# A change to a kernel

A Trainium2 kernel in raw Bass for eight cores. Each change is traced through the code before it is run; then its result is given, and at the end why.

## The inputs

From the reference program:

~~~python
D_MODEL = 2048
BATCH = 4
SEQ = 2048
DEPTH = 1
PLE_DIM = 256
EPS = 1e-6
NEG = -1e30
POOL_WIDTH = D_MODEL // 2
POOL_WINDOWS = (2, 4, 8, 16)
POOL_GROUPS = len(POOL_WINDOWS)
POOL_GROUP_DIM = POOL_WIDTH // POOL_GROUPS
HEAD_DIM = 128
N_HEADS = (D_MODEL // 2) // HEAD_DIM
N_KV_GROUPS = 2
HEADS_PER_GROUP = N_HEADS // N_KV_GROUPS
NSA_WIDTH = N_HEADS * HEAD_DIM
KV_WIDTH = N_KV_GROUPS * HEAD_DIM
N_BRANCH = 3
IN_WIDTH = POOL_WIDTH + NSA_WIDTH + 6 * KV_WIDTH + N_HEADS * N_BRANCH
ATTN_SCALE = HEAD_DIM ** -0.5
CMP_BLOCK = 32
CMP_STRIDE = 16
CMP_HIDDEN = 128
SEL_BLOCK = 64
N_SELECT = 16
SEL_QCHUNK = 32
WINDOW = 512
WIN_QBLOCK = 128
ROPE_THETA = 500000.0
ROPE_DIM = HEAD_DIM // 4
D_FF = -(-8 * D_MODEL // (3 * 256)) * 256
kernel_name = "hymba_pool_nsa_swiglu_ple"
def setup_inputs(seed: int = 0) -> dict:
    key = jax.random.key(seed)
    ks = jax.random.split(key, 24)
    f32 = jnp.float32
    L = DEPTH
    def nrm(k, shape, scale):
        return jax.random.normal(k, shape, f32) * scale
    def gain(k, shape):
        return 1.0 + 0.02 * jax.random.normal(k, shape, f32)
    return {
        'x': jax.random.normal(ks[0], (BATCH, SEQ, D_MODEL), f32),
        'p': jax.random.normal(ks[1], (DEPTH, BATCH, SEQ, PLE_DIM), f32),
        'in_norm_g': gain(ks[2], (L, D_MODEL)),
        'w_in': nrm(ks[3], (L, D_MODEL, IN_WIDTH), D_MODEL ** -0.5),
        'pool_w': nrm(ks[4], (L, POOL_GROUPS, POOL_GROUP_DIM, POOL_GROUP_DIM), POOL_GROUP_DIM ** -0.5),
        'pool_scale': gain(ks[5], (L, POOL_WIDTH)),
        'cmp_k_pe': nrm(ks[6], (L, CMP_BLOCK, HEAD_DIM), 0.02),
        'cmp_k_w1': nrm(ks[7], (L, CMP_BLOCK * HEAD_DIM, CMP_HIDDEN), (CMP_BLOCK * HEAD_DIM) ** -0.5),
        'cmp_k_w2': nrm(ks[8], (L, CMP_HIDDEN, HEAD_DIM), CMP_HIDDEN ** -0.5),
        'cmp_v_pe': nrm(ks[9], (L, CMP_BLOCK, HEAD_DIM), 0.02),
        'cmp_v_w1': nrm(ks[10], (L, CMP_BLOCK * HEAD_DIM, CMP_HIDDEN), (CMP_BLOCK * HEAD_DIM) ** -0.5),
        'cmp_v_w2': nrm(ks[11], (L, CMP_HIDDEN, HEAD_DIM), CMP_HIDDEN ** -0.5),
        'w_out': nrm(ks[12], (L, D_MODEL, D_MODEL), D_MODEL ** -0.5),
        'ffn_norm_g': gain(ks[13], (L, D_MODEL)),
        'w_gate': nrm(ks[14], (L, D_MODEL, D_FF), D_MODEL ** -0.5),
        'w_up': nrm(ks[15], (L, D_MODEL, D_FF), D_MODEL ** -0.5),
        'w_down': nrm(ks[16], (L, D_FF, D_MODEL), D_FF ** -0.5),
        'ple_norm_g': gain(ks[17], (L, D_MODEL)),
        'w_ple_gate': nrm(ks[18], (L, D_MODEL, D_MODEL), D_MODEL ** -0.5),
        'w_ple_proj': nrm(ks[19], (L, PLE_DIM, D_MODEL), PLE_DIM ** -0.5),
        'final_norm_g': gain(ks[20], (D_MODEL,)),
    }
~~~

## The kernel

This version passes the check below. Parts that the changes do not touch are left out, as marked.

~~~python
import numpy as np
from contextlib import ExitStack
import concourse.bass as bass
import concourse.mybir as mybir
from concourse.bass_utils import run_bass_kernel_spmd
F32 = mybir.dt.float32
BF16 = mybir.dt.bfloat16
AF = mybir.ActivationFunctionType
ALU = mybir.AluOpType
BIG = 1.0e30
SCALE = 128.0 ** -0.5
ARENA_BYTES = 212000
X_ORDER = [0, 1, 4, 6, 12, 2, 3, 5, 7, 13, 14, 15, 8, 9, 10, 11]
NQ_FF = [(0, 12), (12, 22), (22, 34), (34, 44)]
class Signal:
    def __init__(self, sem, counts, counted):
        self.sem = sem
        self.counts = counts
        self.counted = counted
        self.n = 0
    def up(self, point):
        self.n += 1
        self.counts[point] = self.n
        return self.sem, 1
    def landed(self, point):
        self.n += 16
        self.counts[point] = self.n
        return self.sem, 16
    def at(self, point):
        return self.sem, self.counts[point] if self.counted else 1
class Arena:
    def __init__(self, nc, nbytes):
        self.nbytes = nbytes
        self.t = nc.alloc_sbuf_tensor("arena", [128, nbytes // 4], F32)
# ... lines 35 to 51 left out
    def __init__(self, arena, start, end, name=""):
        self.a = arena
        self.p = start
        self.end = end
        self.name = name
    def take(self, shape, dtype=F32, parts=128):
        n = int(np.prod(shape)) * (2 if dtype == BF16 else 4)
        n = (n + 31) // 32 * 32
        off = self.p
        self.p += n
        assert self.p <= self.end, ("carver overflow", self.name, self.p, self.end)
        return self.a.view(off, shape, dtype, parts)
def plan_projection():
    plan = []
# ... lines 66 to 69 left out
    def bank(group, b=None):
        if b is None:
            b = turn[0] % 5
            turn[0] += 1
        before = tenant.get(b)
        tenant[b] = group
        return b, before
    def outer(kind, lts, banks, dcs):
        plan.append(("mm", kind, tuple(lts), tuple(banks), tuple(dcs)))
    def ev_a(kind, lt, b):
        sl = None
        if kind != 1:
            sl = stages[0] % 2
            stages[0] += 1
        plan.append(("eva", kind, lt, b, sl, stages[0] - 1))
        return sl, stages[0] - 1
    def ev_b(kind, lt, sl, nth):
        if kind != 1:
            plan.append(("evb", kind, lt, sl, nth))
    def step(new=None):
        done = None
        if begun:
            kind, lt, b = begun.pop(0)
            done = (kind, lt) + ev_a(kind, lt, b)
        if moved:
            ev_b(*moved.pop(0))
        if done is not None:
            moved.append(done)
        if new is not None:
            begun.append(new)
    def proj(kind, lt, extra=()):
        b, before = bank((kind, lt))
        outer(kind, (lt,), ((b, before),), range(16))
        step((kind, lt, b))
        plan.extend(extra)
    t4 = (0, 1, 2, 3)
    b0 = [bank((0, lt), lt) for lt in t4]
# ... lines 107 to 127 left out
    def prep(ch, j):
        if ch < 4 and (ch, j) not in prepared:
            prepared.add((ch, j))
            return [("prep", ch, j)]
        return []
    for ch in (1, 2, 3):
        lts = [4 * ch + i for i in range(4)]
        banks = [bank((0, lt)) for lt in lts]
        for j in range(8):
            plan.extend(prep(ch, j))
            if ch == 1 and j < 2:
                ev_b(*e[2 + j])
# ... lines 140 to 146 left out
        plan.append(("stat1", ch))
        begun.extend((0, lt, bb[0]) for lt, bb in zip(lts, banks))
        step()
        outer(1, lts[0:1], (b,), range(6, 16))
        step((1, lts[0], b[0]))
        plan.extend(prep(ch + 1, 0))
        spread = {2: ([("diag", 0)], [("bcast", 0), ("diag", 1)], [("bcast", 1)]),
                  3: ([("diag", 2)], [("bcast", 2), ("diag", 3)], [("bcast", 3)])}.get(ch, ([], [], []))
        proj(1, lts[1], spread[0])
        plan.extend(prep(ch + 1, 1))
        proj(1, lts[2], prep(ch + 1, 2) + spread[1])
        step()
# ... lines 159 to 168 left out
        b, before = bank((5, i))
# ... lines 170 to 177 left out
FRATE = 80.0 / 150.0
AHEAD = 3
def plan_attention():
    steps = []
    extra = []
    for oi in range(16):
# ... lines 184 to 187 left out
        at = {}
        if oi + 1 < 16:
# ... lines 190 to 192 left out
            for k, f in enumerate(nxt):
                at.setdefault((0, min(6, 3 + ot), min(6, 3 + ot), 8, ntot - 3)[k], []).append(f)
        n = 0
        for br in (1, 2):
# ... lines 197 to 213 left out
    plan = []
# ... lines 215 to 217 left out
    def pour():
# ... lines 219 to 222 left out
        elif f[0] == "u1":
            plan.append(f)
            plan.extend(late)
            late[:] = [("fin", f[1])]
        else:
            plan.extend(late)
            late[:] = []
            plan.append(f + (held6[0],))
            held6[0] = f
    def on7(what):
        plan.append(what + (held7[0],))
        held7[0] = what
# ... lines 235 to 238 left out
    for i in range(len(steps) + AHEAD):
# ... lines 240 to 251 left out
        if credit >= 1.0 and len(fill) > 1:
            pour()
            credit -= 1.0
        if len(fill) <= 1 and not loaded:
            plan.append(("wo",))
            loaded = True
        j = i - AHEAD
        if j >= 0:
# ... lines 260 to 274 left out
def plan_rest(end_of_attention):
    plan = []
    later = []
    count = {"n": 0, "sq": 0, "mid": 0, "norm": 0, "gu": 0, "dn": 0, "ss": 0, "gs": 0, "out": 0}
    def take(key):
        count[key] += 1
        return count[key] - 1
    def square(first):
        if first is None:
            return None
        return (take("sq"), "last" if first == "last" else "first" if first else take("mid"))
    def nsum(pc):
        return lambda: plan.append(("ns", take("norm"), pc))
    def nscale(pc, gi, out=False):
        def f():
            k = count["norm"] - 1
            base = None
            if out:
                base = count["out"]
                count["out"] += 16
            plan.append(("nb", k, pc))
            later.extend(("nx", k, pc, gi, m, base) for m in range(16))
        return f
    def flush():
        plan.extend(later)
        del later[:]
    def blocks(todo, hooks, rate=2):
        for i, f in enumerate(todo):
            f()
            plan.extend(later[:rate])
            del later[:rate]
            for h in hooks.get(i, ()):
                h()
    def o_block(q, mm, t):
        def f():
            m = X_ORDER[q * 4 + mm]
            plan.append(("o", take("n"), q, mm, m, t, square("last" if q == 3 and mm == 3 else q == 0 and mm == 0)))
        return f
    order = [(0, 0), (0, 1), (1, 0), (1, 1), (2, 0), (3, 0), (2, 1), (3, 1)]
    blocks([o_block(q, mm, t) for (q, t) in order for mm in range(4)],
           {0: [lambda: plan.extend([end_of_attention, ("hres",)])], 24: [nsum(0)], 26: [nscale(0, 0)]}, 4)
    flush()
    gu_last = {}
    dn_last = {}
    def g_block(g, half, ci, t):
        def f():
            n = take("n")
            take("n")
            gu_last[g] = n
            plan.append(("g", n, g, half, ci, t, take("ss")))
        return f
    def load_gu(g):
        plan.append(("ldg", g, gu_last.get(g - 2)))
    def load_dn(fq, mq):
        k = take("dn")
        plan.append(("ldd", k, fq, mq, dn_last.get(k - 2)))
        return k
    def d_block(k, fq, mq, mm, t, sq):
        def f():
            n = take("n")
            dn_last[k] = n
            c0, c1 = NQ_FF[fq]
            plan.append(("d", n, k, mm, mq * 4 + mm, t, c1 - c0, square(sq(mq * 4 + mm))))
        return f
    for fq, (c0, c1) in enumerate(NQ_FF):
        grps = list(range(c0 // 2, c1 // 2))
        ks = []
        if fq == 0:
            load_gu(1)
            ks = [load_dn(0, 0), load_dn(0, 1)]
            blocks([g_block(g, half, g * 2 + half, t) for t in range(2) for g in range(2) for half in range(2)],
                   {0: [nsum(1)], 1: [nscale(1, 0)]}, 8)
            grps = grps[2:]
        for g in grps:
            load_gu(g)
            if not ks and g == grps[1]:
                ks = [load_dn(fq, 0), load_dn(fq, 1)]
            blocks([g_block(g, half, g * 2 + half - c0, t) for half in range(2) for t in range(2)], {})
        if fq < 3:
            for mq in range(4):
                if mq >= 2:
                    ks.append(load_dn(fq, mq))
                blocks([d_block(ks[mq], fq, mq, mm, t, lambda m: None) for t in range(2) for mm in range(4)], {})
        else:
            last = lambda m: "last" if m == 15 else m == 0
            plan.append(("ldx", gu_last[20]))
            plan.append(("pg", 0, gu_last[21]))
            blocks([d_block(ks[0], 3, 0, mm, t, last) for t in range(2) for mm in range(4)], {})
            k3 = load_dn(3, 3)
            ks += ["x", k3]
            blocks([d_block(ks[mq], 3, mq, mm, t, last) for t in range(2) for mq in (1, 2, 3) for mm in range(4)],
                   {12: [nsum(0)], 14: [nscale(0, 1)]}, 2)
            flush()
            plan.append(("pg", 1, dn_last["x"]))
    plan.append(("pg", 2, dn_last[k3]))
    plan.append(("pg", 3, dn_last[k3]))
    def f_block(q, mm, pc):
        def f():
            n = take("n")
            take("n")
            m = q * 4 + mm
            plan.append(("f", n, q, mm, m, pc, take("gs"), square("last" if m == 15 else m == 0)))
        return f
    blocks([f_block(q, mm, 0) for q in range(4) for mm in range(4)] + [f_block(q, mm, 1) for q in (0, 1) for mm in range(4)],
           {0: [nsum(1)], 2: [nscale(1, 1)], 16: [nsum(0)]}, 2)
    flush()
    nscale(0, 2, True)()
    plan.extend(("gain0", i) for i in range(16 - NPZ, 16))
    hooks = {i: [lambda i=i: plan.append(("gain", i))] for i in range(NPG)}
    hooks[9] = [nsum(2)]
    hooks[11] = [nscale(2, 2, True)]
    blocks([f_block(q, mm, pc) for pc in (2, 3) for q in (2, 3) for mm in range(4)], hooks, 2)
    plan.append(("root",))
    plan.extend(later[:1])
    del later[:1]
    nsum(3)()
    plan.extend(later[:2])
    del later[:2]
    plan.append(("nbl", count["norm"] - 1, take("n")))
    flush()
    plan.append(("tail",))
    return plan
NPG = 6
NPZ = 6
GRP = [(0, 2), (2, 4), (4, NPG), (NPG, 9), (9, 12), (12, 14), (14, 16)]
PIECES = {0: (0, 0, 512), 1: (1, 0, 512), 2: (1, 0, 256), 3: (1, 256, 512)}
NOT_ = 14
def emit(counts, counted):
    nc = bass.Bass("TRN2", target_bir_lowering=False)
    def din(name, shape):
        return nc.dram_tensor(name, list(shape), F32, kind="ExternalInput").ap()
    xin_d = din("xin", [32, 128, 1024])
    xT_d = din("xT", [16, 128, 1024])
    pT_d = din("pT", [128, 2048])
    gcol_d = din("gcol", [128, 64])
    wU_d = din("wU", [8, 128, 16 * 128])
    wB_d = din("wB", [5, 128, 16 * 512])
    wG_d = din("wG", [128, 16 * 24])
    poolw_d = din("poolw", [128, 4 * 2 * 256])
    pscale_d = din("pscale", [128, 8])
    w1k_d = din("w1k", [128, 32 * 128])
    w1v_d = din("w1v", [128, 32 * 128])
    w2k_d = din("w2k", [128, 128])
    w2v_d = din("w2v", [128, 128])
    pek_d = din("pekT", [128, 32])
    pev_d = din("pevT", [128, 32])
    wout_d = din("wout", [4, 128, 16 * 512])
    wg_d = din("wgate", [22, 128, 16 * 256])
    wu_d = din("wup", [22, 128, 16 * 256])
    wd_d = din("wdown", [16, 128, 12 * 512])
    wpg_d = din("wpg", [4, 128, 16 * 512])
    wpp_d = din("wpp", [4, 128, 2 * 512])
    c_cos_d = din("c_cos", [128, 16 * 32])
    c_sin_d = din("c_sin", [128, 16 * 32])
    c_cvalid_d = din("c_cvalid", [128, 1024])
    c_overlap_d = din("c_overlap", [128, 32])
# ... lines 431 to 435 left out
    out_d = nc.dram_tensor("out", [16, 128, 1024], F32, kind="ExternalOutput").ap()
    st = ExitStack()
    A = Arena(nc, ARENA_BYTES)
    ps = [st.enter_context(nc.psum_tensor(f"ps{i}", [128, 512], F32)) for i in range(8)]
    psb = [p[:].bitcast(BF16) for p in ps]
    def signal(name):
        return Signal(st.enter_context(nc.semaphore(name)), counts.setdefault(name, {}), counted)
    def flat(ap):
        return ap.rearrange("p a b -> p (a b)")
    CONST_END = 26624
    CC = Carver(A, 0, CONST_END, "const")
# ... lines 447 to 459 left out
    GF_OFF = CC.p
# ... lines 461 to 474 left out
    PC = Carver(A, CONST_END, ARENA_BYTES, "persist")
    Q_OFF = PC.p
    qT = PC.take([2, 8, 4, 128], BF16)
    K_OFF = PC.p
    kall = PC.take([8, 2048], BF16)
    v1 = PC.take([4, 16, 132], BF16)
    YMIX_OFF = PC.p
# ... lines 482 to 486 left out
    SLOT = {"A": T0 + 65536, "B": YMIX_OFF + 16384, "C": Q_OFF}
    END0 = T0 + 65536 + 16384
    xs = [A.view(YMIX_OFF + 4096 * i, [2, 512]) for i in range(4)]
    TK = Carver(A, K_OFF, K_OFF + 16384, "prep")
# ... lines 491 to 494 left out
    EC = Carver(A, END0, ARENA_BYTES, "end")
# ... lines 496 to 498 left out
    GFC = Carver(A, GF_OFF, GF_OFF + 8192, "gfc")
    rstdB = GFC.take([8, 144])
    hid = GFC.take([3, 256])
    SMC = Carver(A, CC.p, CONST_END, "small")
# ... lines 503 to 512 left out
    AC = Carver(A, K_OFF + 16384, K_OFF + 32768, "attn")
# ... lines 514 to 518 left out
    PT = [A.view(END0 + 1024 * i, [4, 128], BF16) for i in range(4)]
    HID_OFF = GF_OFF + 4608
# ... lines 521 to 528 left out
    D_END = CONST_END + 65536
# ... lines 530 to 537 left out
    TMP = Carver(A, 768, 12288, "tmp")
# ... lines 539 to 542 left out
    GF = Carver(A, GF_OFF, GF_OFF + 8192, "gf")
# ... lines 544 to 550 left out
    bcS = A.view(T0 + 16384, [256], F32)
    bcZ = A.view(T0 + 16384 + 1024, [512], F32)
    l_gcol, l_tri, l_idf, l_cos, l_sin, l_invc, l_psc, l_vb, l_selb, l_cval, l_E = (
        signal("l_" + n) for n in "gcol tri idf cos sin invc psc vb selb cval E".split())
# ... lines 555 to 573 left out
    pe_s, pe_c1, pe_pv, pe_yt, pe_neg, pe_u, pe_yp = (signal("pe_" + n) for n in "s c1 pv yt neg u yp".split())
    pe_blk, pe_ns, pe_nb = (signal("pe_" + n) for n in "blk ns nb".split())
    a_sq, a_xg, a_ev, a_rt, a_bc, a_cb, a_hid, a_z, a_gate = (signal("a_" + n) for n in "sq xg ev rt bc cb hid z gate".split())
    a_exp, a_yp, a_sq2, a_ns, a_sg, a_gain, a_bcS = (signal("a_" + n) for n in "exp yp sq2 ns sg gain bcS".split())
    a_gz, a_bcZ, p_nz = signal("a_gz"), signal("a_bcZ"), signal("p_nz")
    v_xg, v_acc, v_st, v_rsc, v_dg, v_rt, v_rope, v_ev, v_co = (signal("v_" + n) for n in "xg acc st rsc dg rt rope ev co".split())
    v_rs, v_o1, v_o2, v_c1, v_top, v_sel, v_neg, v_yt, v_u, v_fin = (signal("v_" + n) for n in "rs o1 o2 c1 top sel neg yt u fin".split())
    v_add, v_mul, v_nr, v_nd, v_nx, v_fm, v_og = (signal("v_" + n) for n in "add mul nr nd nx fm og".split())
# ... lines 582 to 585 left out
    def sync(s):
        def load_x(n):
            s.dma_start(out=flat(xs[n % 4]), in_=xin_d[n]).then_inc(*l_xs[n % 4].landed(n))
# ... lines 589 to 591 left out
        for step in P1:
# ... lines 593 to 607 left out
        def load_h(m):
            s.dma_start(out=flat(hres[m]), in_=xT_d[m]).then_inc(*l_h[m].landed("h"))
        score_of = {}
        value_of = {}
        for step in P2:
# ... lines 613 to 632 left out
        for step in P3:
            if step[0] == "hres":
# ... lines 635 to 637 left out
                for m in X_ORDER[12:]:
                    load_h(m)
            elif step[0] == "nx" and step[5] is not None:
                _, k, pc, gi, m, base = step
                t, c0, c1 = PIECES[pc]
                b = (base + m) % NOT_
                if pc == 0 and m >= 16 - NPZ:
                    s.wait_ge(*p_nz.at(m))
                else:
                    s.wait_ge(*v_nx.at((k, m)))
                s.dma_start(out=out_d[m][:, t * 512 + c0:t * 512 + c1], in_=outt[b][:, 0:c1 - c0]).then_inc(*d_out[b].landed(("o", base + m)))
            elif step[0] == "tail":
                for gi, (m0, m1) in enumerate(GRP):
                    if m0 < NPG:
                        continue
                    s.wait_ge(*v_og.at(m1 - 1))
# ... lines 654 to 659 left out
    def gpsimd(p):
        p.memset(ones_f, 1.0).then_inc(*p_one.up(0))
        p.memset(nstt[:, 7, :], 1e-6).then_inc(*p_one.up(1))
        def load_w(slot, key):
            w, src = {"A": wA, "B": wB, "C": wC}[slot], wB_d[key]
            for u in range(4):
                p.dma_start(out=flat(w[:, 4 * u:4 * u + 4, :]), in_=src[:, 2048 * u:2048 * (u + 1)]).then_inc(*l_w[slot, u].landed(key))
# ... lines 667 to 691 left out
        for step in P1:
# ... lines 693 to 708 left out
        def load_u(c):
            p.dma_start(out=flat(Uc[c % 4]), in_=wU_d[c]).then_inc(*l_wU[c % 4].landed(c))
# ... lines 711 to 713 left out
        for step in P2:
# ... lines 715 to 740 left out
        def load_gu(g):
            i = (g % 2) * 2
            p.dma_start(out=flat(wgu[i]), in_=wg_d[g]).then_inc(*l_gu[i].landed(g))
            p.dma_start(out=flat(wgu[i + 1]), in_=wu_d[g]).then_inc(*l_gu[i + 1].landed(g))
# ... lines 745 to 749 left out
        for step in P3:
            if step[0] in ("o", "d", "f"):
                how = step[-1]
                if how is not None and how[1] not in ("first", "last"):
                    pc = step[5]
                    t, c0, c1 = PIECES[pc]
                    k = how[1]
                    a_ = acc[t][:, c0:c1]
                    p.wait_ge(*a_sq2.at(how[0]))
                    if added is not None:
                        p.wait_ge(*p_acc.at(added))
                    added = k
                    p.tensor_tensor(out=a_, in0=a_, in1=sq[k % 2][:, 0:c1 - c0], op=ALU.add).then_inc(*p_acc.up(k))
            elif step[0] == "ldg":
                g, blk = step[1:]
                if g == 1:
                    p.wait_ge(*pe_blk.at(31))
                elif blk is not None:
                    p.wait_ge(*pe_blk.at(blk + 1))
                load_gu(g)
            elif step[0] == "ldd":
                k, fq, mq, blk = step[1:]
                if blk is not None:
                    p.wait_ge(*pe_blk.at(blk))
                p.dma_start(out=flat(wdn[k % 2]), in_=wd_d[fq * 4 + mq]).then_inc(*l_dn[k % 2].landed(k))
# ... lines 775 to 777 left out
            elif step[0] == "pg":
# ... lines 779 to 781 left out
                p.dma_start(out=flat(wpp[q]), in_=wpp_d[q]).then_inc(*l_pp[q].landed("pp"))
            elif step[0] == "nx" and step[2] == 0 and step[5] is not None and step[4] >= 16 - NPZ:
                m = step[4]
                b = (step[5] + m) % NOT_
                p.wait_ge(*a_gz.at(m))
                if step[5] + m >= NOT_:
                    p.wait_ge(*d_out[b].at(("o", step[5] + m - NOT_)))
                p.tensor_tensor(out=outt[b], in0=hres[m][:, 0, :], in1=bcZ, op=ALU.mult).then_inc(*p_nz.up(m))
            elif step[0] == "tail":
                p.wait_ge(*a_bcS.at(0))
                for m in range(NPG):
                    p.tensor_tensor(out=og[:, m], in0=hres[m][:, 1, 256:512], in1=bcS, op=ALU.mult).then_inc(*p_og.up(m))
    def scalar(a):
        def square_x(n):
            k = n % 2
            a.wait_ge(*l_xs[n % 4].at(n))
            if n % 8 == 0:
                if n:
                    a.wait_ge(*v_acc.at(("F", n // 8 - 1)))
                a.activation(out=acc2, in_=xs[n % 4], func=AF.Square).then_inc(*a_sq.up(n))
            else:
                if n > 2:
                    a.wait_ge(*v_acc.at(n - 2 if (n - 2) % 8 else n - 4))
                a.activation(out=sqb[k], in_=xs[n % 4], func=AF.Square).then_inc(*a_sq.up(n))
        for step in P1:
            if step[0] == "prep":
# ... lines 808 to 811 left out
                if n == 0:
                    a.wait_ge(*l_gcol.at(0))
                a.activation(out=xg[:, d, ch * 512:(ch + 1) * 512], in_=xs[n % 4][:, 1, :], func=AF.Copy, scale=gcol[:, 3, d:d + 1]).then_inc(*a_xg.up(n))
            elif step[0] == "stat1":
                ch = step[1]
                a.wait_ge(*v_st.at(ch))
                a.activation(out=stt0[:, ch, 4:8], in_=stt0[:, ch, 0:4], func=AF.Sqrt).then_inc(*a_rt.up(ch))
            elif step[0] == "bcast":
                ch = step[1]
                a.wait_ge(*pe_bc.at(ch))
                a.activation(out=rstdB[:, 2 * ch:2 * ch + 2, :], in_=ps[7][:, 0:288].rearrange("p (a b) -> p a b", a=2), func=AF.Copy).then_inc(*a_bc.up(ch))
            elif step[0] == "eva":
                _, kind, lt, b, sl, nth = step
# ... lines 825 to 827 left out
                if kind == 1:
                    if lt == 0:
                        a.wait_ge(*p_v1.at(0))
                    a.activation(out=v1[:, :, lt, 0:128], in_=p4, func=AF.Copy, scale=rsc[:, lt:lt + 1]).then_inc(*a_ev.up((kind, lt)))
                else:
                    if nth >= 2:
                        a.wait_ge(*pe_tr.at(nth - 2))
                    a.activation(out=stage[sl], in_=p4, func=AF.Copy, scale=rsc[:, lt:lt + 1]).then_inc(*a_ev.up((kind, lt)))
            elif step[0] == "bias":
                kv = step[1]
                a.wait_ge(*pe_cb.at(kv))
                a.activation(out=cbias[:, kv, 0:1], in_=ps[7][:, 508 + kv:509 + kv], func=AF.Copy).then_inc(*a_cb.up(kv))
            elif step[0] == "hid" and step[2] == 1:
                kv = step[1]
# ... lines 842 to 844 left out
                else:
                    a.wait_ge(*p_gelu.at((0, 1)))
                a.activation(out=x_, in_=ps[7][:, 0:254], func=AF.Identity, bias=cbias[:, kv, 0:1]).then_inc(*a_hid.up((kv, 0)))
                a.wait_ge(*a_hid.at((kv, 0)))
                a.activation(out=y_, in_=x_, func=AF.Square, scale=0.044715 ** 0.5).then_inc(*a_hid.up((kv, 1)))
            elif step[0] == "gelu":
                kv = step[1]
                a.wait_ge(*p_y.at((kv, 1)))
                a.activation(out=z_, in_=y_, func=AF.Sigmoid, scale=1.5957691216057308).then_inc(*a_z.up(kv))
            elif step[0] == "gate":
                _, i, b, before = step
                lt = 2 * i + 1
                a.wait_ge(*pe_grp.at((5, i)))
                a.activation(out=gsig[:, i, :], in_=ps[b][:, 0:24], func=AF.Sigmoid, scale=rsc[:, lt:lt + 1]).then_inc(*a_gate.up(i))
            elif step[0] == "c0":
                a.wait_ge(*pe_s.at(("c", 0)))
                a.activation(out=PTc[0].rearrange("p r t -> p (r t)"), in_=ps[7][:], func=AF.Exp, scale=SCALE).then_inc(*a_exp.up(("c", 0)))
        for step in P2:
            if step[0] == "c0":
                _, oi, k = step
                a.wait_ge(*pe_s.at(k))
                if oi >= 2:
                    a.wait_ge(*pe_c1.at((oi - 2, 3)))
                a.activation(out=PTc[oi % 2].rearrange("p r t -> p (r t)"), in_=ps[k % 2][:], func=AF.Exp, scale=SCALE).then_inc(*a_exp.up(k))
            elif step[0] == "A":
                _, i, k, oi, br, kt, si, nst = step
                first = kt == 0 and not (br == 1 and oi % 8 >= 4)
                a.wait_ge(*pe_s.at(k))
                if i >= 4:
                    a.wait_ge(*pe_pv.at(i - 4))
                if first:
                    if i < 2:
                        a.wait_ge(*l_vb.at(0))
                    a.activation(out=PT[i % 4].rearrange("p r t -> p (r t)"), in_=ps[k % 2][:], func=AF.Exp, scale=SCALE, bias=vb[:, 0:1]).then_inc(*a_exp.up(k))
                else:
                    a.activation(out=PT[i % 4].rearrange("p r t -> p (r t)"), in_=ps[k % 2][:], func=AF.Exp, scale=SCALE).then_inc(*a_exp.up(k))
            elif step[0] == "yp":
                m = step[1]
# ... lines 883 to 886 left out
                for dch in range(2):
                    ch = gi * 2 + dch
                    a.activation(out=ymixT[:, ch, q * 256:(q + 1) * 256], in_=ps[6][:, dch * 256:(dch + 1) * 256], func=AF.Copy, scale=pscale[:, ch:ch + 1]).then_inc(*a_yp.up((m, dch)))
        def square(how, n, m, pc):
            if how is None:
                return
            t, c0, c1 = PIECES[pc]
            h = hres[m][:, t, c0:c1]
            a.wait_ge(*v_add.at(n))
            if how[1] == "last":
                dst = sqL[:, 0:c1 - c0]
            elif how[1] == "first":
                dst = acc[t][:, c0:c1]
            else:
                k = how[1]
                dst = sq[k % 2][:, 0:c1 - c0]
                if k >= 2:
                    a.wait_ge(*p_acc.at(k - 2))
            a.activation(out=dst, in_=h, func=AF.Square).then_inc(*a_sq2.up(how[0]))
        for step in P3:
            if step[0] == "o":
                _, n, q, mm, m, t, how = step
                square(how, n, m, t)
            elif step[0] == "d":
                _, n, k, mm, m, t, ncq, how = step
                square(how, n, m, t)
            elif step[0] == "g":
                _, n, g, half, ci, t, ss = step
                a.wait_ge(*pe_blk.at(n))
                if ss >= 2:
                    a.wait_ge(*v_mul.at(ss - 2))
                a.activation(out=sgt[ss % 2], in_=ps[n % 6][:], func=AF.Silu).then_inc(*a_sg.up(n))
            elif step[0] == "f":
                _, n, q, mm, m, pc, gs, how = step
                t, c0, c1 = PIECES[pc]
                w = c1 - c0
                a.wait_ge(*pe_blk.at(n))
                if gs >= 2:
                    a.wait_ge(*v_add.at(n - 4))
                a.activation(out=sgt[gs % 2][:, 0:w], in_=ps[n % 6][:, 0:w], func=AF.Sigmoid).then_inc(*a_sg.up(n))
                square(how, n, m, pc)
            elif step[0] == "ns":
                _, k, pc = step
                nj = (PIECES[pc][2] - PIECES[pc][1]) // 128
                a.wait_ge(*pe_ns.at(k))
                a.activation(out=nstt[:, k, 4:4 + nj], in_=ps[6][:, 0:nj], func=AF.Sqrt, scale=1.0 / 2048, bias=nstt[:, 7, 0:1]).then_inc(*a_ns.up(k))
            elif step[0] == "gain":
                m = step[1]
                a.activation(out=hres[m][:, 1, 256:512], in_=hres[m][:, 1, 256:512], func=AF.Copy, scale=gcol[:, 2, m:m + 1]).then_inc(*a_gain.up(m))
            elif step[0] == "gain0":
                m = step[1]
                if m == 16 - NPZ:
                    a.wait_ge(*pe_nb.at(4))
                    a.activation(out=bcZ, in_=ps[7][:], func=AF.Copy).then_inc(*a_bcZ.up(0))
                a.activation(out=hres[m][:, 0, :], in_=hres[m][:, 0, :], func=AF.Copy, scale=gcol[:, 2, m:m + 1]).then_inc(*a_gz.up(m))
            elif step[0] == "root":
                a.activation(out=nstt[:, 7, 4:5], in_=ones_f[:, 0:1], func=AF.Sqrt)
            elif step[0] == "tail":
                a.wait_ge(*pe_nb.at(6))
                a.activation(out=bcS, in_=ps[nb_last % 6][:, 0:256], func=AF.Copy).then_inc(*a_bcS.up(0))
                for gi, (m0, m1) in enumerate(GRP):
                    if m0 < NPG:
                        a.wait_ge(*p_og.at(m1 - 1))
                        a.dma_start(out=out_d[m0:m1, :, 768:1024].rearrange("m p t -> p m t"), in_=og[:, m0:m1]).then_inc(*d_og[gi].landed(("og", gi)))
    def vector(v):
        for step in P1:
            if step[0] == "prep":
                _, ch, j = step
                n = ch * 8 + j
                d = 2 * j
                if n == 0:
                    v.wait_ge(*l_gcol.at(0))
                v.wait_ge(*l_xs[n % 4].at(n))
                v.tensor_scalar(out=xg[:, d, ch * 512:(ch + 1) * 512], in0=xs[n % 4][:, 0, :], scalar1=gcol[:, 3, d:d + 1], scalar2=None, op0=ALU.mult).then_inc(*v_xg.up(n))
                if j > 0:
                    v.wait_ge(*a_sq.at(n))
                    if j > 1:
                        v.wait_ge(*v_acc.at(n - 1))
                    v.tensor_tensor(out=acc2, in0=acc2, in1=sqb[n % 2], op=ALU.add).then_inc(*v_acc.up(n))
                if j == 7:
                    v.wait_ge(*v_acc.at(n))
                    v.tensor_tensor(out=accF, in0=acc2[:, 0, :], in1=acc2[:, 1, :], op=ALU.add).then_inc(*v_acc.up(("F", ch)))
            elif step[0] == "stat1":
                ch = step[1]
                v.wait_ge(*pe_st.at(ch))
                v.tensor_scalar(out=stt0[:, ch, 0:4], in0=ps[7][:, 0:4], scalar1=1.0 / 2048, scalar2=1e-6, op0=ALU.mult, op1=ALU.add).then_inc(*v_st.up(ch))
                v.wait_ge(*a_rt.at(ch))
                v.reciprocal(out=rsc[:, 4 * ch:4 * ch + 4], in_=stt0[:, ch, 4:8]).then_inc(*v_rsc.up(ch))
            elif step[0] == "diag":
                ch = step[1]
                if ch == 0:
                    v.wait_ge(*l_idf.at(0))
                else:
                    v.wait_ge(*pe_bc.at(ch - 1))
                v.wait_ge(*v_rsc.at(ch))
                for j in range(4):
                    v.tensor_scalar(out=diag0[:, j], in0=ident_f, scalar1=rsc[:, 4 * ch + j:4 * ch + j + 1], scalar2=None, op0=ALU.mult).then_inc(*v_dg.up((ch, j)))
            elif step[0] == "eva" and step[1] != 1:
                _, kind, lt, b, sl, nth = step
# ... lines 986 to 1025 left out
        for step in P2:
# ... lines 1027 to 1091 left out
                    v.scalar_tensor_tensor(out=pl.rearrange("p (a b) -> p a b", a=2), in0=cur[:, :, 16:144], scalar=0.5 / (1 << gi), in1=ubuf[n % 2][:, :, 16:144], op0=ALU.mult, op1=ALU.subtract).then_inc(*v_fin.up(n))
        for step in P3:
            if step[0] == "yt":
                transposed(v, step[1])
            elif step[0] == "o":
                _, n, q, mm, m, t, how = step
                v.wait_ge(*pe_blk.at(n))
                if t == 0:
                    v.wait_ge(*l_h[m].at("h"))
                v.tensor_tensor(out=hres[m][:, t, :], in0=ps[n % 6][:], in1=hres[m][:, t, :], op=ALU.add).then_inc(*v_add.up(n))
            elif step[0] == "g":
                _, n, g, half, ci, t, ss = step
                v.wait_ge(*pe_blk.at(n + 1))
                v.wait_ge(*a_sg.at(n))
                v.tensor_tensor(out=hT[:, ci, t * 512:(t + 1) * 512], in0=ps[(n + 1) % 6][:], in1=sgt[ss % 2], op=ALU.mult).then_inc(*v_mul.up(ss))
            elif step[0] == "d":
                _, n, k, mm, m, t, ncq, how = step
                v.wait_ge(*pe_blk.at(n))
                v.tensor_tensor(out=hres[m][:, t, :], in0=ps[n % 6][:], in1=hres[m][:, t, :], op=ALU.add).then_inc(*v_add.up(n))
            elif step[0] == "f":
                _, n, q, mm, m, pc, gs, how = step
                t, c0, c1 = PIECES[pc]
                g_ = sgt[gs % 2][:, 0:c1 - c0]
                h = hres[m][:, t, c0:c1]
                v.wait_ge(*a_sg.at(n))
                v.tensor_tensor(out=g_, in0=ps[(n + 1) % 6][:, 0:c1 - c0], in1=g_, op=ALU.mult).then_inc(*v_fm.up((gs, 0)))
                v.wait_ge(*v_fm.at((gs, 0)))
                v.tensor_tensor(out=h, in0=g_, in1=h, op=ALU.add).then_inc(*v_add.up(n))
            elif step[0] == "ns":
                _, k, pc = step
                nj = (PIECES[pc][2] - PIECES[pc][1]) // 128
                if k == 0:
                    v.wait_ge(*l_idf.at(0))
                v.wait_ge(*a_ns.at(k))
                v.reciprocal(out=nstt[:, k, 8:8 + nj], in_=nstt[:, k, 4:4 + nj]).then_inc(*v_nr.up(k))
                v.wait_ge(*v_nr.at(k))
                for j in range(nj):
                    v.tensor_scalar(out=diagr[:, j], in0=ident_f, scalar1=nstt[:, k, 8 + j:9 + j], scalar2=None, op0=ALU.mult).then_inc(*v_nd.up((k, j)))
            elif step[0] == "nx":
                _, k, pc, gi, m, base = step
                t, c0, c1 = PIECES[pc]
                if pc == 0 and base is not None and m >= 16 - NPZ:
                    continue
                if m == 0:
                    v.wait_ge(*pe_nb.at(k))
                    v.wait_ge(*v_add.at(add_of[m15_of[k]]))
                if base is None:
                    dst = a2T[t][:, m, :]
                else:
                    b = (base + m) % NOT_
                    if base + m >= NOT_:
                        v.wait_ge(*d_out[b].at(("o", base + m - NOT_)))
                    dst = outt[b][:, 0:c1 - c0]
                v.scalar_tensor_tensor(out=dst, in0=hres[m][:, t, c0:c1], scalar=gcol[:, gi, m:m + 1], in1=ps[7][:, 0:c1 - c0], op0=ALU.mult, op1=ALU.mult).then_inc(*v_nx.up((k, m)))
            elif step[0] == "tail":
                v.wait_ge(*a_bcS.at(0))
                for m in range(NPG, 16):
                    v.scalar_tensor_tensor(out=og[:, m], in0=hres[m][:, 1, 256:512], scalar=gcol[:, 2, m:m + 1], in1=ps[nb_last % 6][:, 0:256], op0=ALU.mult, op1=ALU.mult).then_inc(*v_og.up(m))
    def branch_scale(v, oi, br, dens):
        r_ = rs[scale_no[oi, br] % 2]
        s0 = (oi // 8) * 12 + br
        for i, (h0, h1, ap) in enumerate(dens):
            v.tensor_scalar(out=r_[:, 0, h0:h1], in0=ap, scalar1=1e-30, scalar2=None, op0=ALU.add).then_inc(*v_rs.up((oi, br, i)))
        v.wait_ge(*v_rs.at((oi, br, 1)))
        v.reciprocal(out=r_[:, 1, :], in_=r_[:, 0, :]).then_inc(*v_rs.up((oi, br, 2)))
        v.wait_ge(*v_rs.at((oi, br, 2)))
        if oi < 8 and br == 0:
            v.wait_ge(*a_gate.at(oi))
        v.tensor_tensor(out=r_[:, 2, :], in0=r_[:, 1, :], in1=gsig[:, oi % 8, s0:s0 + 10:3], op=ALU.mult).then_inc(*v_rs.up((oi, br, 3)))
        v.wait_ge(*v_rs.at((oi, br, 3)))
        return r_
    def cmp_at(oi, r):
        if oi == 0:
            return (7, 340) if r == 3 else (6, 161 * r)
        return 4 + r // 2, 161 * (r % 2)
    def importance_and_scale(v, oi):
        v.wait_ge(*pe_c1.at((oi, 3)))
        if oi == 0:
            dens = [(3, 4, ps[7][:, 468:469]), (0, 3, ps[6][:, 128:451:161])]
        else:
            dens = [(2, 4, ps[5][:, 128:290:161]), (0, 2, ps[4][:, 128:290:161])]
        r_ = branch_scale(v, oi, 0, dens)
        if oi % 8 >= 4:
            ib = impb[oi % 2]
            for n, r in enumerate((2, 3, 0, 1)):
                b, c0 = cmp_at(oi, r)
                if n == 0:
                    v.tensor_scalar(out=ib, in0=ps[b][:, c0 + 129:c0 + 161], scalar1=r_[:, 1, r:r + 1], scalar2=None, op0=ALU.mult).then_inc(*v_c1.up(("i", oi, n)))
                else:
                    v.wait_ge(*v_c1.at(("i", oi, n - 1)))
                    v.scalar_tensor_tensor(out=ib, in0=ps[b][:, c0 + 129:c0 + 161], scalar=r_[:, 1, r:r + 1], in1=ib, op0=ALU.mult, op1=ALU.add).then_inc(*v_c1.up(("i", oi, n) if n < 3 else ("imp", oi)))
    def weigh_compressed(v, oi):
        r_ = rs[scale_no[oi, 0] % 2]
        for r in (2, 3, 0, 1):
            b, c0 = cmp_at(oi, r)
            v.tensor_scalar(out=oaccs[oi % 3][:, r, :], in0=ps[b][:, c0:c0 + 128], scalar1=r_[:, 2, r:r + 1], scalar2=None, op0=ALU.mult).then_inc(*v_c1.up((oi, r)))
    def transposed(v, oi):
        g, ot = oi // 8, oi % 8
        v.wait_ge(*pe_yt.at(oi))
        v.tensor_copy(out=ymixT[:, 8 + g * 4:12 + g * 4, ot * 128:(ot + 1) * 128], in_=psb[7][:, 0:512].rearrange("p (r t) -> p r t", r=4)).then_inc(*v_yt.up(oi))
    end_of = {(step[2], step[3]): step[1] for step in P2 if step[0] == "B" and step[5] == step[6] - 1}
    scale_no = {(0, 0): 0}
    for step in P2:
        if step[0] in ("c1", "ev"):
# ... lines 1196 to 1199 left out
    for i, step in enumerate(P3):
        if step[0] in ("o", "d", "f"):
# ... lines 1202 to 1205 left out
    def tensor(t):
        ready = set()
        scored7 = None
        def bank_left(before):
            if before is None:
                return
            if before[0] == 1:
                t.wait_ge(*a_ev.at(before))
            elif before[0] == 5:
                t.wait_ge(*a_gate.at(before[1]))
            else:
                t.wait_ge(*v_rope.at(rope_no[before]))
        for step in P1:
            if step[0] == "mm":
# ... lines 1220 to 1222 left out
                for dc in dcs:
                    if (kind, dc // 4) not in ready:
                        ready.add((kind, dc // 4))
                        t.wait_ge(*l_w[slot, dc // 4].at(kind))
# ... lines 1227 to 1238 left out
            elif step[0] == "stat1":
# ... lines 1240 to 1247 left out
                for j in range(4):
                    mm = t.matmul(ps[7][:, j:j + 1], lhsT=accF[:, j * 128:(j + 1) * 128], rhs=ones_f[:, 0:1], start=True, stop=True)
                mm.then_inc(*pe_st.up(ch))
            elif step[0] == "bcast":
# ... lines 1252 to 1256 left out
                t.matmul(ps[7][:, 0:288].rearrange("p (a b) -> p a b", a=2), lhsT=ones_f, rhs=flat(diag0).rearrange("p (a b) -> p a b", a=2)[:, :, 112:256],
                         start=True, stop=True).then_inc(*pe_bc.up(ch))
            elif step[0] == "evb":
                _, kind, lt, sl, nth = step
# ... lines 1261 to 1295 left out
            elif step[0] == "cout":
# ... lines 1297 to 1302 left out
                else:
                    t.wait_ge(*v_co.at((0, 1)))
                t.matmul(ps[7][:, 0:127], lhsT=w2[0], rhs=geluT[:, g, 0:127], start=True, stop=True).then_inc(*pe_co.up((g, 0)))
                t.wait_ge(*v_co.at((g, 0)))
                t.matmul(ps[7][0:127, 128:256], lhsT=geluT[:, 2 + g, 0:127], rhs=w2[1], start=True, stop=True).then_inc(*pe_co.up((g, 1)))
            elif step[0] == "gate":
                _, i, b, before = step
# ... lines 1310 to 1329 left out
        def bank_free(k):
            if k >= 2:
                t.wait_ge(*a_exp.at(k - 2))
            else:
                bank_left(last_in[k])
        def left6(before):
            if before[0] == "u":
                t.wait_ge(*v_u.at(before[1]))
            elif before[0] == "yp":
                t.wait_ge(*a_yp.at((before[1], 1)))
            else:
                t.wait_ge(*v_c1.at((0, 1)))
                t.wait_ge(*v_ev.at(copied_all))
        def left7(before):
            if before[0] == "yt":
                t.wait_ge(*v_yt.at(before[1]))
            elif before[0] == "c3":
                t.wait_ge(*v_neg.at(before[1]))
            else:
                t.wait_ge(*v_c1.at((0, 3)))
        def transposes(oi):
            t.wait_ge(*v_o2.at((oi, 3)))
            for r in range(4):
                mm = t.transpose(out=psb[7][:, r * 128:(r + 1) * 128], in_=obf[oi % 2][:, r, :], identity=ident)
            mm.then_inc(*pe_yt.up(oi))
        for step in P2:
# ... lines 1356 to 1373 left out
            elif step[0] == "A":
# ... lines 1375 to 1387 left out
                bank_free(k)
                mm = t.matmul(ps[k % 2][:], lhsT=kall[:, row, kt * 128:(kt + 1) * 128], rhs=qT[:, g, ot].rearrange("p r t -> p (r t)"), start=True, stop=(m is None and not chosen))
                if chosen:
                    mm = t.matmul(ps[k % 2][:].rearrange("p (r t) -> p r t", r=4), lhsT=Emat[:, kt, :], rhs=negT[:, g, ot - 4].unsqueeze(1).to_broadcast([128, 4, 128]), start=False, stop=(m is None))
                if m is not None:
                    mm = t.matmul(ps[k % 2][:].rearrange("p (r t) -> p r t", r=4), lhsT=ident, rhs=m.unsqueeze(1).to_broadcast([128, 4, 128]), start=False, stop=True)
                mm.then_inc(*pe_s.up(k))
            elif step[0] == "B":
# ... lines 1396 to 1409 left out
                for r in range(4):
                    mm = t.matmul(ps[2 * br + r // 2][:, 129 * (r % 2):129 * (r % 2) + 129], lhsT=PT[i % 4][:, r, :], rhs=v1[:, vk, kt, 0:129], start=(si == 0 and r % 2 == 0), stop=(si == nst - 1), skip_group_check=True)
                mm.then_inc(*pe_pv.up(i))
            elif step[0] == "yt":
# ... lines 1414 to 1428 left out
            elif step[0] == "yp":
# ... lines 1430 to 1435 left out
                for dch in range(2):
                    for cc in range(2):
                        mm = t.matmul(ps[6][:, dch * 256:(dch + 1) * 256], lhsT=poolw[:, gi, cc, dch * 128:(dch + 1) * 128], rhs=pooled[m % 2][:, cc, :], start=(cc == 0 and dch == 0), stop=(cc == 1), skip_group_check=True)
                mm.then_inc(*pe_yp.up(m))
        left = {}
# ... lines 1441 to 1459 left out
        for step in P3:
# ... lines 1461 to 1463 left out
            elif step[0] == "o":
                _, n, q, mm_, m, tt, how = step
                left[n] = ("add", n)
                block_bank(n)
                if q not in seen:
                    seen.add(q)
                    t.wait_ge(*l_wo[q].at("wo"))
                if ("y", tt) not in seen:
                    seen.add(("y", tt))
                    t.wait_ge(*a_yp.at((15, 1)))
# ... lines 1474 to 1477 left out
            elif step[0] == "g":
# ... lines 1479 to 1482 left out
                for w_, b in ((i, n), (i + 1, n + 1)):
                    block_bank(b)
                    if ("g", g, w_) not in seen:
                        seen.add(("g", g, w_))
                        t.wait_ge(*l_gu[w_].at(g))
                    for dc in range(16):
                        if ("a", tt) not in seen:
                            t.wait_ge(*v_nx.at((tt, dc)))
                        mm = t.matmul(ps[b % 6][:], lhsT=wgu[w_][:, dc, half * 128:(half + 1) * 128], rhs=a2T[tt][:, dc, :], start=(dc == 0), stop=(dc == 15))
                    seen.add(("a", tt))
                    mm.then_inc(*pe_blk.up(b))
            elif step[0] == "d":
# ... lines 1495 to 1497 left out
                if k == "x":
                    w = wdx
                    if ("d", k) not in seen:
                        t.wait_ge(*l_dx.at(0))
                else:
                    w = wdn[k % 2]
                    if ("d", k) not in seen:
                        t.wait_ge(*l_dn[k % 2].at(k))
                seen.add(("d", k))
                if ("h", k, tt) not in seen:
                    seen.add(("h", k, tt))
                    t.wait_ge(*v_mul.at(hidden[k] if tt else hidden[k] - 1))
# ... lines 1510 to 1512 left out
            elif step[0] == "f":
# ... lines 1514 to 1518 left out
                block_bank(n + 1)
                if ("p", q) not in seen:
                    t.wait_ge(*l_pp[q].at("pp"))
                if "pT" not in seen:
                    seen.add("pT")
                    t.wait_ge(*l_pT.at(0))
                for c2 in range(2):
                    mm = t.matmul(ps[(n + 1) % 6][:, 0:w], lhsT=wpp[q][:, c2, mm_ * 128:(mm_ + 1) * 128], rhs=pT[:, c2, tt * 512 + c0:tt * 512 + c1], start=(c2 == 0), stop=(c2 == 1))
                block_bank(n)
                if ("p", q) not in seen:
                    seen.add(("p", q))
                    t.wait_ge(*l_pg[q].at("pg"))
                for dc in range(16):
                    if ("f", tt) not in seen:
                        t.wait_ge(*v_nx.at((2 + tt, dc)))
                    mm = t.matmul(ps[n % 6][:, 0:w], lhsT=wpg[q][:, dc, mm_ * 128:(mm_ + 1) * 128], rhs=a2T[tt][:, dc, c0:c1], start=(dc == 0), stop=(dc == 15))
# ... lines 1535 to 1549 left out
            elif step[0] == "nb":
# ... lines 1551 to 1553 left out
                if k == 5:
                    t.wait_ge(*v_nx.at((4, 15 - NPZ)))
                    t.wait_ge(*a_bcZ.at(0))
                elif k:
                    t.wait_ge(*v_nx.at((k - 1, 15)))
                t.matmul(ps[7][:, 0:w], lhsT=ones_f, rhs=sqL[:, 0:w], start=True, stop=True).then_inc(*pe_nb.up(k))
            elif step[0] == "nbl":
                _, k, n = step
                t.wait_ge(*v_nd.at((k, 1)))
                block_bank(n)
                t.matmul(ps[n % 6][:, 0:256], lhsT=ones_f, rhs=sqL[:, 0:256], start=True, stop=True).then_inc(*pe_nb.up(k))
    def compressed_scores(t, oi, b):
        g, ot = oi // 8, oi % 8
        t.matmul(ps[b][:], lhsT=kcmpT[:, g, :], rhs=qT[:, g, ot].rearrange("p r t -> p (r t)"), start=True, stop=False)
        m = cvalid[:, ot * 128:(ot + 1) * 128]
        return t.matmul(ps[b][:].rearrange("p (r t) -> p r t", r=4), lhsT=ident, rhs=m.unsqueeze(1).to_broadcast([128, 4, 128]), start=False, stop=True)
    def compressed_values(t, oi):
        for r in range(4):
            b, c0 = cmp_at(oi, r)
            t.matmul(ps[b][:, c0:c0 + 161], lhsT=PTc[oi % 2][:, r, :], rhs=vcmp1[:, oi // 8, 0:161], start=(r in ((0, 3) if oi == 0 else (0, 2))), stop=True, skip_group_check=True).then_inc(*pe_c1.up((oi, r)))
    rope_no = {(step[1], step[2]): step[5] for step in P1 if step[0] == "eva"}
    copy_no = {(step[1], step[2]): step[4] for step in P1 if step[0] == "evb"}
# ... lines 1576 to 1578 left out
    for step in P1:
# ... lines 1580 to 1594 left out
    for step in P3:
# ... lines 1596 to 1599 left out
        if step[0] in ("o", "d", "f") and step[-1] is not None:
# ... lines 1601 to 1618 left out
def build():
    counts = {}
    emit(counts, False)
    return emit(counts, True)
def _tile_cols(W, c0, n):
    return np.ascontiguousarray(W[:, c0:c0 + n].reshape(16, 128, n).transpose(1, 0, 2).reshape(128, 16 * n))
def _consts(th):
    f32 = np.float32
    off = 128 * (1 - th)
    L = np.arange(2048)
# ... lines 1629 to 1634 left out
    def tokmaj(a):
        w = a.shape[1]
        return np.ascontiguousarray(a.reshape(16, 128, w).transpose(1, 0, 2).reshape(128, 16 * w))
# ... lines 1638 to 1650 left out
    E = np.zeros((128, 16, 128), f32)
# ... lines 1652 to 1668 left out
def _own_local():
    return np.concatenate([np.arange(256 * i + 128, 256 * i + 256) for i in range(8)])
def _tile_wide(W):
    return np.ascontiguousarray(W.reshape(16, 128, 512).transpose(1, 0, 2).reshape(128, 16 * 512))
# ... lines 1673 to 1720 left out
_NC_CACHE = {}
# ... lines 1722 to 1738 left out
~~~

## The check

Each version is built for the chip and then run in the instruction-level simulator with its race detector on. The run must end, and the outputs must be finite and agree with the reference within bounds. A version can fail by a data race, a semaphore race, a deadlock, NaN or inf, wrong values, a read of memory that it has not written, or a refusal by the build. The simulator fills memory that was never written with NaN and refuses most reads of bytes that still belong to an earlier tile.

## Change 1, to the kernel above

~~~diff
--- before.py
+++ after.py
@@ -379,10 +379,11 @@
            {0: [nsum(1)], 2: [nscale(1, 1)], 16: [nsum(0)]}, 2)
     flush()
     nscale(0, 2, True)()
-    plan.extend(("gain0", i) for i in range(16 - NPZ, 16))
-    hooks = {i: [lambda i=i: plan.append(("gain", i))] for i in range(NPG)}
-    hooks[9] = [nsum(2)]
-    hooks[11] = [nscale(2, 2, True)]
+    hooks = {i: [lambda i=i: plan.append(("gain0", 16 - NPZ + i))] for i in range(NPZ)}
+    for i in range(NPG):
+        hooks.setdefault(7 + i, []).append(lambda i=i: plan.append(("gain", i)))
+    hooks[9].append(nsum(2))
+    hooks[11].append(nscale(2, 2, True))
     blocks([f_block(q, mm, pc) for pc in (2, 3) for q in (2, 3) for mm in range(4)], hooks, 2)
     plan.append(("root",))
     plan.extend(later[:1])
~~~

### Trace

1. The diff, in order.
 - Removed: `plan.extend(("gain0", i) ...)`, six `gain0` steps (m = 10..15) placed straight after `nscale(0, 2, True)()`. On ScalarE these read `ps[7]`, write `bcZ`, scale `hres[m][:, 0, :]` and raise `a_bcZ`, `a_gz`.
 - Added: `hooks` keys 0..5, one `gain0` each, m = 10 + i.
 - Moved: `gain` m = 0..5 from hooks 0..5 to 7..12 (`hres[m][:, 1, 256:512]`, `a_gain`).
 - `hooks[9]`, `hooks[11]` now append `nsum(2)` and `nscale(2, 2, True)`.

2. Does the hook table build? `setdefault(7 + i, [])` makes keys 7..12, so `hooks[9]` and `hooks[11]` exist when appended to. The lambdas bind `i=i`. Closed.

3. The new plan order. The norm counter gives k = 4 for this piece: `nsum` calls for pieces 0, 1, 0, 1, 0 make k = 0..4. `nscale` appends `("nb", 4, 0)` and leaves 16 `nx` steps in `later`. `blocks` with rate 2 emits f0, nx 0, nx 1, then hook 0 (`gain0` 10); f1, nx 2, nx 3, `gain0` 11; at i = 5: f5, nx 10, nx 11, `gain0` 15; at i = 7: f7, nx 14, nx 15, `gain` 0.

4. Could GpSimd deadlock? For nx 10 it waits `a_gz.at(10)`, raised after f0 on ScalarE; for nx 15, `a_gz.at(15)`, raised after f5. Both precede in ScalarE order. nx 14 and 15 also wait `d_out` for outputs 0 and 1, stored by sync after `v_nx.at((4, 0))` and `(4, 1)`. Its `p_acc` work on f5 needs only that block's square. No cycle appears.

5. Are the in-place scalings safe? `gain0` m overwrites `hres[m][:, 0, :]`, whose piece-0 adds ended before ScalarE's own squares (`a.wait_ge(*v_add.at(n))`); VectorE skips those columns through `m >= 16 - NPZ: continue`. `gain` touches columns 256:512 of m = 0..5, while nx for piece 2 reads 0:256, and the f blocks left handle m = 8..15. `og` on GpSimd waits `a_bcS`, later in ScalarE's queue than every gain. Closed.

6. Does `sqL` lose protection? PE reads it in `nb` 4; ScalarE rewrites it at the "last" square, m = 15 at f7. `gain0` 10 after f0 still carries `a.wait_ge(*pe_nb.at(4))`, well before f7. Closed by that wait.

7. Does `ps[7]` stay private to one reader? There are two after `nb` 4: ScalarE's `a.activation(out=bcZ, in_=ps[7][:], ...)` and VectorE's nx with `in1=ps[7][:, 0:c1 - c0]`, here all 512 columns. Before the change, ScalarE copied `bcZ` ahead of f0's sigmoid, and VectorE's f0 began with `v.wait_ge(*a_sg.at(n))`. VectorE's nx 0 followed f0, so that increment put the copy before the nx reads.

8. After the change ScalarE runs f0's sigmoid (raises `a_sg`), the f0 square (waits `v_add` of f0), then the wait on `pe_nb` 4 and the copy. VectorE runs f0's multiply, f0's add (raises `v_add`), then nx 0, which waits `pe_nb.at(4)` and `v_add.at(add_of[m15_of[k]])`. Nothing there waits on `a_bcZ`, and nothing on ScalarE waits on `v_nx`. Both are released by f0's add: ScalarE needs one 256-column square before the copy, while VectorE goes through two 512-column nx reads. These intervals overlap. Only nx 2 is ordered after the copy, through `a_sg` of f1.

9. Does a read against a read count? The Trainium skill's PSUM page says the hardware does not arbitrate, and that ScalarE-read with VectorE-read on one bank and quadrant raised `PSUM_COLLISION`, with readers mostly getting wrong data. Both accesses cover all partitions of bank 7. The tail keeps the same rule: VectorE waits `a_bcS.at(0)` before reading `ps[nb_last % 6]`, though it never reads `bcS`.

10. Is PE's next write to bank 7 covered? `nb` 5 at hook 11 waits `v_nx.at((4, 15 - NPZ))` and `a_bcZ.at(0)`; both hold. The write side is closed.

11. Weighing: memory hazards on `hres`, `sqL` and the waits close, and no deadlock appears. The unordered pair left is the `bcZ` copy against nx 0 and nx 1 in bank 7, met on practically any schedule. `block_bank` is left out, but it concerns PE's waits and cannot order ScalarE against VectorE here. The forecast is a PSUM bank conflict reported as a race.

Verdict before the run: it fails with a data race (chance of passing: 12 in 100).

### Result

The version failed with a data race.

~~~text
PsumBankConflict: PSUM bank conflict (core 0): Activation READ(ps7) and the earlier DVE READ(ps7) both use PSUM bank 7, partitions 0-31, and nothing orders them: the earlier instruction is DVE instruction #1289 and engine Activation is only synchronized with DVE instructions through #1287.
Prior Instruction I-15739 : DVE TensorScalarPtr out=[dt.float32@arena_set+27648:[[53000, 128], [1, 512]]] in=[dt.float32@arena_set+7680:[[53000, 128], [1, 512]], dt.float32@arena_set+5617:[[53000, 128], [1, 1]], dt.float32@ps7_set:[[512, 128], [1, 512]]] op0=AluOpType.mult reverse0=False op1=AluOpType.mult reverse1=False apply_transpose=False is_tensor_scalar_addr=False is_scalar_tensor_tensor=True is_tensor_tensor_scan=False negate_second_output=False  update:S[v_nx]++1
Current Instruction I-13227 : ACT Activation out=[dt.float32@arena_set+35840:[[53000, 128], [1, 512]]] in=[dt.float32@ps7_set:[[512, 128], [1, 512]], 0, 1, 0] func=ActivationFunctionType.Copy  update:S[a_bcZ]++1
~~~

## Trying a fix

Step 8 found this fault: the `a_bcZ` copy is unordered against an earlier `v_nx` read of `ps7`. Activation is ordered after DVE only through #1287, while that read is #1289. VectorE must wait for `a_bcZ` before nx 0, which keeps the spread `gain0` steps.

~~~diff
--- before.py
+++ after.py
@@ -1137,4 +1137,6 @@
                     v.wait_ge(*pe_nb.at(k))
                     v.wait_ge(*v_add.at(add_of[m15_of[k]]))
+                    if pc == 0 and base is not None:
+                        v.wait_ge(*a_bcZ.at(0))
                 if base is None:
                     dst = a2T[t][:, m, :]
~~~

The wait puts the `bcZ` copy before every VectorE nx read of norm 4, since nx 0 comes first. The new risk is a cycle: the copy needs `pe_nb` 4 and f0's sigmoid and square, and these need only f0's multiply and add, which VectorE issues before nx 0. No count or memory size changes. The remaining doubt is a second ordering fault in left-out lines that the first one hid. Chance of passing: 92 in 100.

The patched version passed the check.

The run confirms that the wait closes the conflict without deadlock; not run on a chip. It cures the fault and keeps the change, giving up the overlap of the copy with nx 0 and nx 1. "VectorE must wait" is too strong: moving the copy alone ahead of f0 would do. "These need only f0's multiply and add" is false: the sigmoid also waits for `pe_blk`, the square for `p_acc`.

## Why change 1 failed

Reads of one PSUM bank and quadrant by two engines must be ordered; the message and the Trainium skill's PSUM page give the rule. In the passing kernel the copy stood before f0's sigmoid, and VectorE's f0 began with `v.wait_ge(*a_sg.at(n))`, so nx 0 came after it. A chip would be harmed whenever the reads overlap; not run.

The trace in hindsight. The forecast was right, by the right cause; steps 7 and 8 decided it, and step 9 supplied the rule. Step 8 is false in "Only nx 2 is ordered after the copy": VectorE's nx 2 through nx 9 all follow f1's `a_sg` wait. Step 4 is false in "needs only that block's square": the GpSimd add also waits for `p_acc.at(added)`, its own previous increment, which makes no cycle. The result settles that a read against a read counts. That the conclusions of steps 4 to 6 hold is supported by the patched version, which keeps the hook order and passes.

To carry over. When a step that reads a PSUM bank is moved later on one engine, look for the wait through which the other engine's reads of that bank followed it, since two unordered reads of one bank and quadrant already conflict.
